# A change to a kernel

A Trainium2 kernel in Tile. Each change is traced through the code before it is run; then its result is given, and at the end why.

## The inputs

From the reference program:

~~~python
D_MODEL = 1024
BATCH = 1
SEQ = 512
DEPTH = 1
CHUNK = 64
Q_BLOCK = 128
ROPE_THETA = 500000.0
EPS = 1e-6
NEG = -1e30
MLA_HEADS = 8
MLA_Q_LORA = 384
MLA_KV_LORA = 256
MLA_NOPE = 64
MLA_ROPE = 32
MLA_V = 64
DSA_HEADS = 8
DSA_HEAD_DIM = 64
DSA_ROT = DSA_HEAD_DIM // 4
IDX_HEADS = 8
IDX_DIM = 64
IDX_ROT = IDX_DIM // 4
DSA_TOPK_MAX = 256
N_GROUPS = 8
EXPERTS_PER_GROUP = 4
N_EXPERTS = N_GROUPS * EXPERTS_PER_GROUP
EXPERT_FF = 256
TOPK_IN_GROUP = 2
IN_SIZES = (
    MLA_Q_LORA,
    MLA_KV_LORA,
    MLA_ROPE,
    DSA_HEADS * DSA_HEAD_DIM,
    DSA_HEADS * DSA_HEAD_DIM,
    DSA_HEADS * DSA_HEAD_DIM,
    IDX_HEADS * IDX_DIM,
    IDX_DIM,
    IDX_HEADS,
    D_MODEL,
    D_MODEL,
)
IN_WIDTH = sum(IN_SIZES)
N_META = 16
CONV_WIDTH = D_MODEL
CONV_KERNEL = 31
RWKV_HEAD = 64
RWKV_HEADS = D_MODEL // RWKV_HEAD
RWKV_WIDTH = RWKV_HEADS * RWKV_HEAD
DECAY_LORA = 64
ICLR_LORA = 64
GATE_LORA = 160
D_FF = 2816
FFN_KERNEL = 3
ALPHA = (2.0 * DEPTH) ** 0.25
def setup_inputs(seed=0):
    out = dict(first_inputs(seed))
    for name, value in second_inputs(seed + 1).items():
        if name != "x":
            out[name + "_2"] = value
    return out
def setup_inputs(seed=0):
    import zlib
    import numpy as np
    out = dict(_drawn_inputs(seed))
    spreads = {}
    factors = {'mla_q_norm_g': 2.944, 'b_router_group': 2.857, 'b_router_expert': 3.609}
    for name, (base, spread) in spreads.items():
        noise = np.random.default_rng([zlib.crc32(name.encode()), seed]).standard_normal(out[name].shape)
        drawn = base * np.exp(spread * noise) if base else spread * noise
        out[name] = __import__('jax').numpy.asarray(drawn.astype(out[name].dtype))
    for name, factor in factors.items():
        out[name] = (out[name] * factor).astype(out[name].dtype)
    return out
~~~

## The kernel

This version passes the check below. Parts that the changes do not touch are left out, as marked.

~~~python
import math
from contextlib import ExitStack
import numpy as np
import concourse.bass as bass
import concourse.tile as tile
from concourse import mybir
from concourse.bass import ds
from concourse._compat import with_exitstack
F32 = mybir.dt.float32
F32R = mybir.dt.float32r
I32 = mybir.dt.int32
AF = mybir.ActivationFunctionType
OP = mybir.AluOpType
PSUM = bass.MemoryType.PSUM
# ... lines 15 to 21 left out
def _constants():
# ... lines 23 to 64 left out
    c["id32"] = np.tile(np.eye(32, dtype=np.float32), (4, 1))
# ... lines 66 to 79 left out
def tile_blocks(ctx: ExitStack, tc: tile.TileContext, a, out, dbg=None):
    nc = tc.nc
    V, A, G, TE, SY = nc.vector, nc.scalar, nc.gpsimd, nc.tensor, nc.sync
# ... lines 83 to 134 left out
        V.tensor_tensor(l, r, h, op=OP.subtract)
# ... lines 136 to 143 left out
    def wtile1(src, kt, n):
        hs, ls = [], []
        step = 1024 // n
        for k0 in range(0, kt, step):
# ... lines 148 to 153 left out
            hs += [h[:, k * n:(k + 1) * n] for k in range(m)]
            ls += [l[:, k * n:(k + 1) * n] for k in range(m)]
        return hs, ls
    def load_w(w, c0, n, kt=8):
        return wtile1(lambda a_, b_, dst: SY.dma_start(dst, kview(w)[:, a_:b_, c0:c0 + n]), kt, n)
    def mm3(o, lh, ll, rh, rl, start, stop):
        TE.matmul(o, lh, rh, start=start, stop=False)
        TE.matmul(o, lh, rl, start=False, stop=False)
        TE.matmul(o, ll, rh, start=False, stop=stop)
# ... lines 163 to 167 left out
        V.tensor_scalar(s, x, mul, eps, op0=OP.mult, op1=OP.add)
# ... lines 169 to 177 left out
        A.activation(y, x, AF.Sqrt, scale=mul, bias=epst[eps][:p])
        V.reciprocal(y, y)
        return y
    def vectors(name, parts):
        n = sum(sum(k for _, k in rows) for rows in parts)
# ... lines 183 to 185 left out
        for rows in parts:
            w = sum(k for _, k in rows)
            r = U("T", "vecr", n=128)
            if any(src.shape[0] % 128 for src, _ in rows):
# ... lines 190 to 204 left out
    (gmix, gq, gkv, gff), _ = vectors("vec1", [[(a["norm_mix_g"][0], 8), (a["mla_q_norm_g"][0], 3),
# ... lines 206 to 208 left out
    HH, HL = ([U("H", n_, F32R)[:, :512] for _ in range(8)] for n_ in ("hh", "hl"))
# ... lines 210 to 249 left out
        V.tensor_tensor(t[0], x1, co, op=OP.mult)
        V.tensor_tensor(t[1], x_2, si, op=OP.mult)
        V.tensor_tensor(t[2], x_2, co, op=OP.mult)
        V.tensor_tensor(t[3], x1, si, op=OP.mult)
# ... lines 254 to 271 left out
    for bp in range(2):
        for s in range(2):
            b = 2 * bp + s
            for i, (ci, c0, c1) in enumerate(((0, 0, 256), (1, 0, 128), (1, 128, 256), (2, 24, 152))):
                j = U("J", "junk")
                A.activation(j[:, :c1 - c0], CN[ci, bp][:, s, c0:c1], AF.Square,
# ... lines 278 to 300 left out
    for bp in range(2):
        for s in range(2):
            b = 2 * bp + s
            for ci, c0, c1, r_ in ((0, 0, 256, rq), (1, 0, 128, rq), (1, 128, 256, rk), (2, 24, 152, rk)):
                v_ = CN[ci, bp][:, s, c0:c1]
                V.tensor_scalar(v_, v_, r_[:, b:b + 1], None, op0=OP.mult)
    cq, ck = [], []
    for lst, gv, f, ci, c0 in ((cq, gq, 0, 0, 0), (cq, gq, 1, 0, 128), (cq, gq, 2, 1, 0),
                               (ck, gkv, 0, 1, 128), (ck, gkv, 1, 2, 24)):
        p = ps("tp")
        for b in range(4):
            TE.transpose(p[:, b * 128:(b + 1) * 128], CN[ci, b // 2][:, b % 2, c0:c0 + 128], ident)
# ... lines 313 to 315 left out
    def heads_fm(c0, tag, name):
        wh, wl = load_w(w_in, c0, 256)
# ... lines 318 to 336 left out
    for bi in (1, 2, 3):
        nk = 128 * (bi + 1)
        sc, wk = (ua.tile([128, nk], F32, name=f"{n_}{bi}") for n_ in ("sc", "wk"))
        for h in range(8):
            if h % 2 == 0:
                pq = [ps("sps", n=nk) for _ in range(2)]
# ... lines 343 to 364 left out
    def attention(bi, qf, kf, v, mask, scale, o_sb):
        nk = 128 * (bi + 1)
        po = ps("po")
        for f in range(2):
            ptbs, ss = [], [ps("sps", n=nk) for _ in range(2)]
# ... lines 370 to 397 left out
    for c0, nn, src in ((0, 8, a["b_router_group"][0]), (8, 32, a["b_router_expert"][0])):
        SY.dma_start(brt[:, c0:c0 + nn], bass.AP(tensor=src.tensor, offset=src.offset, ap=[[0, 128], [1, nn]]))
    cdr = a["conv_dw_2"][0].rearrange("j c -> (j c)")
    (ln_g, ln_b, mus, w0h, a0h, k_k, k_a, r_k, lxg, lxb, cdb, clg, clb, bgh, l1g, l1b, _, _), vec2 = vectors("vec2", [
# ... lines 402 to 409 left out
        V.tensor_scalar(v_, v_, 0.5, None, op0=OP.mult)
    mu1, k_ah, k_a1 = (cp.tile([128, n_], F32, name=f"vec3{i}") for i, n_ in enumerate((27, 8, 8)))
    V.tensor_scalar(mu1, mus, -1.0, 1.0, op0=OP.mult, op1=OP.add)
    V.tensor_scalar(k_ah, k_a, 0.5, None, op0=OP.mult)
# ... lines 414 to 479 left out
    def mla_attn(qkv):
        qT, kT, va = qkv
        o_sb = [U("O", "oa") for _ in range(2)]
# ... lines 483 to 499 left out
    def dsa_attn(qkv):
        qT, kT, vb = qkv
        o_sb = [U("O", "ob") for _ in range(2)]
# ... lines 503 to 540 left out
        V.tensor_tensor(YA[f], py, YA[f], op=OP.mult)
# ... lines 542 to 564 left out
    def logits(bp, c):
# ... lines 566 to 581 left out
        for b in range(2):
            for f in range(2):
                TE.matmul(plg[:, b * 40:(b + 1) * 40], t[:, (2 * b + f) * 128:(2 * b + f + 1) * 128], wrt[:, 2 * c + f],
                          start=(c == 0 and b == 0 and f == 0), stop=(c == 3 and f == 1), skip_group_check=True)
# ... lines 586 to 663 left out
        V.reduce_max(m, v, axis=X)
        o = st(name + "o", n)
        V.tensor_tensor(o, v, m.to_broadcast([128, 4, n]), op=OP.is_equal)
        V.tensor_tensor(o, o, C(down)[:, None, :].to_broadcast([128, 4, n]), op=OP.mult)
        k = st(name + "k", 1)
        V.reduce_max(k, o, axis=X)
        V.tensor_tensor(o, o, k.to_broadcast([128, 4, n]), op=OP.is_equal)
# ... lines 671 to 680 left out
    V.scalar_tensor_tensor(ig2, o1, LOW, ig, op0=OP.mult, op1=OP.add)
# ... lines 682 to 688 left out
    V.tensor_tensor(d4, o1, o2, op=OP.add)
# ... lines 690 to 718 left out
    V.tensor_tensor(ex, gl, gm.to_broadcast([128, 4, 8]), op=OP.subtract)
    A.activation(ex, ex, AF.Exp)
    sg_ = st("sgr", 1)
    V.reduce_sum(sg_, ex, axis=X)
    V.reciprocal(sg_, sg_)
    w1, w2, e2 = st("w1", 1), st("w2", 1), st("e2x", 1)
    V.tensor_tensor(e2, m2, m1, op=OP.subtract)
    A.activation(e2, e2, AF.Exp)
    V.tensor_scalar(w1, e2, 1.0, None, op0=OP.add)
    V.reciprocal(w1, w1)
    V.tensor_tensor(w2, w1, e2, op=OP.mult)
    V.tensor_tensor(w1, w1, sg_, op=OP.mult)
    V.tensor_tensor(w2, w2, sg_, op=OP.mult)
    c4 = st("c4", 4)
    V.tensor_tensor(c4, o1, w1.to_broadcast([128, 4, 4]), op=OP.mult)
    V.tensor_tensor(d4, o2, w2.to_broadcast([128, 4, 4]), op=OP.mult)
    V.tensor_tensor(c4, c4, d4, op=OP.add)
    spread(Cw, c4)
# ... lines 737 to 740 left out
    def gather(pr_, oh):
# ... lines 742 to 752 left out
        for s in range(2):
            hs, e = slice(64 * s, 64 * s + 64), 4 + 2 * pr_ + s
            A.activation(cw[hs, 1:3], pt[hs, e:e + 33:32], AF.Copy)
# ... lines 756 to 770 left out
    def pair(pr_, cw, XG):
        wg, wu, wd = load_pair(pr_) if pr_ else first
        pg = ps("pg")
        for c0, w in ((0, wg), (256, wu)):
            for k in range(8):
                for s in range(2):
                    TE.matmul(pg[s * 64:(s + 1) * 64, c0:c0 + 256], XG[k][:, s * 64:(s + 1) * 64],
# ... lines 778 to 788 left out
            py = ps("py")
# ... lines 790 to 799 left out
    first = load_pair(0)
# ... lines 801 to 813 left out
    with tc.If(nmax > _CAP):
# ... lines 815 to 819 left out
        with tc.For_i(0, E_, 1) as ei:
# ... lines 821 to 827 left out
            for r in range(4):
# ... lines 829 to 837 left out
                for k in range(8):
# ... lines 839 to 844 left out
                    TE.matmul(pg[:, 0:256], xg, wg[k // 2][:, k % 2 * 256:k % 2 * 256 + 256], start=(k == 0), stop=(k == 7), skip_group_check=True)
                    TE.matmul(pg[:, 256:512], xg, wu[k // 2][:, k % 2 * 256:k % 2 * 256 + 256], start=False, stop=(k == 7), skip_group_check=True)
# ... lines 847 to 866 left out
                    py = ps("py")
# ... lines 868 to 876 left out
    def meta_rows():
        mt = [U("T", "meta")[:16] for _ in range(2)]
# ... lines 879 to 916 left out
    gfin = [U("X", "gfin") for _ in range(2)]
# ... lines 918 to 920 left out
    TY = 12
    xl, HH, HL = [], [], []
    def entry_stats(b):
        xl.append([U("A", "xl") for _ in range(2)])
# ... lines 925 to 934 left out
        V.tensor_tensor(s2, s2, sv, op=OP.add)
# ... lines 936 to 940 left out
        A.activation(xl[b][1], xl[b][1], AF.Identity, scale=rn[:, 0:1], bias=rn[:, 1:2])
# ... lines 942 to 981 left out
    def m2ps(n=264):
        return [m1ps()[:, :n] for _ in range(2)]
    def m1ps():
        return pp.tile([128, 512], F32, name="m2", tag="m2", bufs=4)
    def xps():
        return pxy.tile([128, 512], F32, name="x", tag="x", bufs=2)
# ... lines 988 to 1000 left out
    def wcols(w, c0):
        return wtile([(slice(0, 8), slice(0, 128), kview(w)[:, :, c0:c0 + 128])], 8, 128)
# ... lines 1003 to 1051 left out
        A.activation(d, d, AF.Tanh, scale=0.5)
        V.tensor_scalar(d, d, 0.5, 0.5, op0=OP.mult, op1=OP.add)
# ... lines 1054 to 1066 left out
    def c4(t):
        return t.rearrange("p (c t) -> p c t", c=4)
    def c8(t):
        return t.rearrange("p (c t) -> p c t", c=8)
    ARI = [UX("ARI", "ARI", 1024, 2) for _ in range(2)]
    LL = UX("LL", "LL", 2048)
    Q0S = [UX("Q0", "Q0", 256, 2) for _ in range(2)]
    SI = [UX("SI", "SI", 128, 3) for _ in range(3)]
# ... lines 1075 to 1079 left out
    G.memset(LL[64:128], 0.0)
# ... lines 1081 to 1086 left out
    LL = c8(LL)
    def stage_p(j, z):
# ... lines 1089 to 1092 left out
        for q in range(3):
            c0 = R0 + 1024 * q + 128 * j
            wh, wl = wcols(w2, c0)
# ... lines 1096 to 1104 left out
        for p0, c0 in ((0, 0), (64, 128)):
            V.tensor_tensor(lwl[p0:p0 + 64, c0:c0 + 128], lr[p0:p0 + 64, c0:c0 + 128], lwh[p0:p0 + 64, c0:c0 + 128],
# ... lines 1107 to 1117 left out
        for o, lo_, c0 in ((pw, lo_w, 0), (pa, lo_a, 128)):
            for s in range(2):
                cs_ = slice(s * 264, (s + 1) * 264)
                TE.matmul(o[s], lwh[:, c0:c0 + 128], lo_[:, cs_], start=True, stop=False)
                TE.matmul(o[s], lwl[:, c0:c0 + 128], lo_[:, cs_], start=False, stop=True)
# ... lines 1123 to 1125 left out
        A.activation(lw, lw, AF.Copy, scale=-0.5 * math.exp(-0.5), bias=-0.5 * math.exp(-0.5))
# ... lines 1127 to 1129 left out
        A.activation(an, ka, AF.Copy, scale=-0.5, bias=-0.5)
        A.activation(ka, ka, AF.Identity, scale=k_ah[:, jj], bias=k_a1[:, jj])
        z.lw, z.an, z.ka = lw, an, ka
    def stage_x(j, z):
# ... lines 1134 to 1136 left out
        V.tensor_tensor_scan(lw, smask, lw, 0.0, op0=OP.mult, op1=OP.add)
# ... lines 1138 to 1142 left out
        A.activation(iP, lw, AF.Exp, scale=-1.0)
        sq = P1("sq")
        A.activation(sq, k_, AF.Square, scale=k_k[:, jj])
        for s in range(2):
            s_ = slice(s * 264, (s + 1) * 264)
            pn = xps()[:, :264]
# ... lines 1149 to 1152 left out
        BK = [c4(UX("BK", "BK", 512, 2)) for _ in range(2)]
# ... lines 1154 to 1156 left out
        for i in range(2):
            t0 = 16 + 256 * i
            kc = c4(k_[:, t0:t0 + 256])
            V.scalar_tensor_tensor(AR[i][:, :, 3, 1:64], kc[:, :, 1:], k_k[:, jj], c4(P_[:, t0:t0 + 256])[:, :, :63],
                                   op0=OP.mult, op1=OP.mult)
            A.activation(AR[i][:, :, 3, 0:1], kc[:, :, 0:1], AF.Copy, scale=k_k[:, jj])
            V.tensor_tensor(AR[i][:, :, 1], c4(r_[:, t0:t0 + 256]), c4(P_[:, t0:t0 + 256]), op=OP.mult)
# ... lines 1164 to 1168 left out
        V.tensor_tensor(t, t, sq, op=OP.mult)
        k2 = z.ka
        V.tensor_tensor(k2, k_, k2, op=OP.mult)
        for src, o64 in ((t, 0), (k2, 64)):
            for i in range(2):
                t0 = 16 + 256 * i
                V.tensor_tensor(BK[i][:, :, o64:o64 + 64], c4(src[:, t0:t0 + 256]), c4(iP[:, t0:t0 + 256]), op=OP.mult)
            V.tensor_tensor(BK0[:, o64 // 2:o64 // 2 + 16], src[:, 0:16], iP[:, 0:16], op=OP.mult)
        SA = [c8(UX("SA", "SA", 512, 2)) for _ in range(2)]
        QQ = [UX("QQ", "QQ", 1024, 2).rearrange("p (c x n) -> p c x n", c=4, n=64) for _ in range(2)]
        for i in range(2):
            pp_ = [c4(xps()) for _ in range(2)]
            for c in range(4):
                for h in range(2):
                    hs = slice(h * 64, (h + 1) * 64)
                    TE.matmul(pp_[h][:, c], BK[i][hs, c], AR[i][hs, c, 1::2], start=True, stop=True)
            for h in range(2):
                V.tensor_tensor(QQ[i][:, :, 1 + h], pp_[h][:, :, 0:64],
                                C("cmask")[:, None, 64:128].to_broadcast([128, 4, 64]), op=OP.mult)
                V.tensor_tensor(SA[h][:, 4 * i:4 * i + 4], pp_[h][:, :, 64:128],
                                C("cmask")[:, None, 0:64].to_broadcast([128, 4, 64]), op=OP.mult)
            pt = c4(xps())
            for c in range(4):
                TE.transpose(pt[:, c], BK[i][:, c], ident)
            A.activation(QQ[i][:, :, 0::3], pt.rearrange("p c (h n) -> p c h n", h=2), AF.Copy)
        p0 = xps()
        Q0 = z.Q0 = Q0S[j % 2]
        SC0 = S1("SC0")[:64].rearrange("p (h t) -> p h t", h=2)
        for h in range(2):
            p = p0[:64, h * 64:(h + 1) * 64]
            TE.matmul(p, BK0[h * 64:(h + 1) * 64], AR0[h * 64:(h + 1) * 64], start=True, stop=True)
            V.tensor_tensor(SC0[:, h], p, C("cmask0", 64), op=OP.mult)
            A.activation(Q0[:64, 64 + 64 * h:96 + 64 * h], SC0[:, h, 32:64], AF.Copy)
        WV0 = z.WV0 = S1("WV0").rearrange("p (h v) -> p h v", h=2)
        G.memset(WV0[:64], 0.0)
        pv = p0[:, 128:256]
        TE.matmul(pv[0:16, 0:128], v_[:, 0:16], C("cen"), start=True, stop=True)
        A.activation(WV0[32:48], pv[0:16, 0:128].rearrange("p (h v) -> p h v", h=2), AF.Copy)
        pv = c4(xps())
        for c in range(4):
            TE.matmul(pv[:, c], v_[:, 16 + 128 * c:144 + 128 * c], C("cen"), start=True, stop=True)
        for o in range(2):
            A.activation(LL[64:128, o::2, 64:192], pv[o * 64:(o + 1) * 64], AF.Copy)
        V.scalar_tensor_tensor(r_, r_, r_k[:, jj], k2, op0=OP.mult, op1=OP.mult)
        bv = z.bv = UX("bv", "bv", N2, 2)
        for s in range(2):
            pb = xps()
            s_ = slice(s * 264, (s + 1) * 264)
            TE.matmul(pb[:, :264], C("blk"), r_[:, s_], start=True, stop=True)
            V.tensor_tensor(bv[:, s_], pb[:, :264], v_[:, s_], op=OP.mult)
        pt = p0[:, 256:384]
        TE.transpose(pt[:64, 0:128], BK0, ident)
        A.activation(Q0[:64].rearrange("p (x n) -> p x n", n=64)[:, 0::3],
                     pt[:64, 0:128].rearrange("p (h n) -> p h n", h=2), AF.Copy)
        RT = c8(UX("RT", "RT", 1024))
        for i in range(2):
            p = c4(xps())
            for c in range(4):
                TE.transpose(p[:64, c], AR[i][:, c, 3], ident)
            for h in range(2):
                hs = slice(h * 64, (h + 1) * 64)
                A.activation(RT[hs, 4 * i:4 * i + 4, hs], p[:64, :, hs], AF.Copy)
        p = c8(xps())
        for c in range(8):
            for h in range(2):
                TE.matmul(p[h * 64:(h + 1) * 64, c], SA[h][64:128, c], LL[64:128, c, 64 + 64 * h:128 + 64 * h],
                          start=True, stop=True, tile_position=(64, h * 64))
        for h in range(2):
            hs = slice(h * 64, (h + 1) * 64)
            A.activation(RT[hs, :, 64 - h * 64:128 - h * 64], p[hs], AF.Copy)
        p = xps()
        for h in range(2):
            TE.matmul(p[h * 64:(h + 1) * 64, 0:64], SC0[32:64, h], WV0[32:64, h],
                      start=True, stop=True, tile_position=(32, h * 64))
        LV0 = u2.tile([128, 64], F32, name="LV0", bufs=2)
        A.activation(LV0, p[:, 0:64], AF.Copy)
        NX = UX("NX", "NX", 512, 3).rearrange("p (c w t) -> p c w t", c=8, w=2)
        NX0 = S1("NX0")[:, :64].rearrange("p (w t) -> p w t", w=2)
        id32 = C("id32")
        G.memset(NX0[:, 0], 0.0)
        for h in range(2):
            for q in range(2):
                qs, po_ = slice(q * 32, q * 32 + 32), h * 64 + q * 32
                A.activation(NX[po_:po_ + 32, :, 0], SA[h][qs, :, q * 32:q * 32 + 32], AF.Copy)
            V.tensor_copy(NX0[h * 64:h * 64 + 32, 0], SC0[0:32, h, 0:32])
        for st_ in range(5):
            first, last = st_ == 0, st_ == 4
# ... lines 1256 to 1274 stand in the diff
            first, last = st_ == 0, st_ == 3
            w0_, w1_ = int(last), 1 if first else 2
            NT = S1("NT0")[:, :32]
            V.transpose(NT, NX0[:, 0])
            p = p0[:, 64 * st_:64 * st_ + 64].rearrange("p (w t) -> p w t", w=2)
            for q in range(4):
                qs = slice(32 * q, 32 * q + 32)
                TE.matmul(p[qs, w0_:w1_], NT[qs], NX0[qs, w0_:w1_], start=True, stop=True,
                          tile_position=(32 * q, 32 * q))
            nx = S1("NX0")[:, :64].rearrange("p (w t) -> p w t", w=2)
            if first:
                V.tensor_tensor(nx[:, 1], NX0[:, 0], id32, op=OP.add)
            else:
                V.tensor_tensor(nx[:, 1], p[:, 1], NX0[:, 1], op=OP.add)
            if not last:
                A.activation(nx[:, 0], p[:, 0], AF.Copy)
            NX0 = nx
        XT = c8(S2("XT"))
        V.transpose(XT, NX[:, :, 1])
        X64 = c8(UX("X64", "X64", 512))
        No = c8(S2("No"))
        G.memset(X64, 0.0)
        for h in range(2):
            for q in range(2):
                ps_ = slice(h * 64 + q * 32, h * 64 + q * 32 + 32)
                A.activation(X64[ps_, :, q * 32:q * 32 + 32], NX[ps_, :, 1], AF.Copy)
            A.activation(No[h * 64:h * 64 + 32], SA[h][0:32, :, 32:64], AF.Copy)
        p = c8(xps())
        for c in range(8):
            for h in range(2):
                lo, hi = slice(h * 64, h * 64 + 32), slice(h * 64 + 32, h * 64 + 64)
                TE.matmul(p[hi, c, 0:32], No[lo, c], XT[lo, c], start=True, stop=True,
                          tile_position=(h * 64, h * 64 + 32))
        ZT = c8(S2("ZT"))
        for h in range(2):
            hi = slice(h * 64 + 32, h * 64 + 64)
            A.activation(ZT[hi], p[hi, :, 0:32], AF.Copy)
        p = c8(xps())
        for c in range(8):
            for h in range(2):
                lo, hi = slice(h * 64, h * 64 + 32), slice(h * 64 + 32, h * 64 + 64)
                TE.matmul(p[lo, c, 0:32], ZT[hi, c], NX[hi, c, 1], start=True, stop=True,
                          tile_position=(h * 64 + 32, h * 64))
        for h in range(2):
            lo = slice(h * 64, h * 64 + 32)
            A.activation(X64[lo, :, 32:64], p[lo, :, 0:32], AF.Copy)
        p = xps()
        for h in range(2):
            TE.matmul(p[h * 64:h * 64 + 32, 0:64], NX0[h * 64:h * 64 + 32, 1], LV0[h * 64:h * 64 + 32],
# ... lines 1324 to 1338 stand in the diff
                p = c4(xps())
                hc = slice(128 * h, 128 * h + 128)
                for c in range(4):
                    TE.matmul(p[:, c], LL[:, 4 * i + c, hc], QQ[i].rearrange("p c x n -> p c (x n)")[:, c, hc],
                              start=True, stop=True)
                ks, vs = slice(64 * h, 64 * h + 64), slice(64 - 64 * h, 128 - 64 * h)
                V.tensor_tensor(GE[i][ks, :, h], p[ks],
                                AR[i].rearrange("p c x n -> p c (x n)")[ks, :, 64 * h:64 * h + 128], op=OP.add)
                A.activation(GE[i][vs, :, h], p[vs], AF.Copy)
    def stage_y(j, z):
        jj = slice(j, j + 1)
        Yt = u2.tile([128, 576], F32, name="Yt", tag="Y", bufs=3).rearrange("p (c v) -> p c v", c=9)
        for g in range(3):
            p = yps()[:, :384].rearrange("p (c h v) -> p c h v", c=3, h=2)
            for i in range(3):
                c = 3 * g + i - 1
                for h in range(2):
                    if c < 0:
                        TE.matmul(p[:, i, h], z.Q0[:64, 128 * h:128 * h + 128], z.WV0[:64, h], start=True, stop=True)
                    else:
                        TE.matmul(p[:, i, h], z.GE[c // 4][:, c % 4, h], S[:, 64 * h:64 * h + 64], start=True, stop=True)
                if c < 7:
                    S = SI[(c + 1) % 3]
                    pc_ = z.PC[:, c:c + 1] if c >= 0 else z.PC[:, 8:9]
                    V.tensor_scalar(S[0:64, 0:64], p[0:64, i, 0], pc_[0:64], None, op0=OP.mult)
                    A.activation(S[64:128, 64:128], p[64:128, i, 1], AF.Copy, scale=pc_[64:128])
            for h in range(2):
                ts = slice(64 - 64 * h, 128 - 64 * h)
                A.activation(Yt[ts, 3 * g:3 * g + 3], p[ts, :, h], AF.Copy)
        sq = u2.tile([128, 576], F32, name="sqy", tag="Y", bufs=3).rearrange("p (c v) -> p c v", c=9)
        A.activation(sq, Yt, AF.Square)
        vs = u2.tile([128, 9], F32, name="vs", bufs=2)
        V.reduce_sum(vs, sq, axis=X)
        rr = rsqrt(vs, 9, 1.0 / 64, 64e-5)
        V.tensor_tensor(Yt, Yt, rr[:, :, None].to_broadcast([128, 9, 64]), op=OP.mult)
        o = UX("Yo", "orw", N2, 1)
        for c0, c1 in ((0, 1), (1, 9)):
            pt = c8(yps())
            for c in range(c0, c1):
                for h in range(2):
                    hs, ts = slice(64 * h, 64 * h + 64), slice(64 - 64 * h, 128 - 64 * h)
                    TE.matmul(pt[hs, c - c0], Yt[ts, c], ident[ts, ts], start=True, stop=True,
                              tile_position=(64 - 64 * h, 64 * h))
            if c0:
                V.scalar_tensor_tensor(o[:, 16:], pt.rearrange("p c t -> p (c t)"), lxg[:, jj], z.bv[:, 16:],
                                       op0=OP.mult, op1=OP.add)
            else:
                V.scalar_tensor_tensor(o[:, :16], pt[:, 0, :16], lxg[:, jj], z.bv[:, :16], op0=OP.mult, op1=OP.add)
        gh, gl = z.g
        for s in range(2):
            s_ = slice(s * 264, (s + 1) * 264)
            pg = yps()[:, :264]
            mm3(pg, gh[:, :128], gl, lo_g[0][:, s_], lo_g[1][:, s_], True, False)
            TE.matmul(pg, gh[:96, 128:], lo_x[:96, s_], start=False, stop=True)
            V.scalar_tensor_tensor(o[:, s_], o[:, s_], lxb[:, jj], pg, op0=OP.add, op1=OP.mult)
        if j < 7:
            SY.dma_start(ORW[j], o)
        else:
            z.os = CVT("osh", F32R)[:, TY:], CVT("osl", F32R)[:, TY:]
            halve(o[:, TY:], *z.os)
        if dbg:
            dbg(f"orw{j}", o)
    def conv_tile(f):
        wh, wl = wcols(w2, 1024 + 128 * f)
        p = m2ps()
        fm_mm(p, wh, wl, HH, HL)
        th = TH("th")
        for q, t in hv(p, th):
            A.activation(t, q, AF.Tanh, scale=0.5)
        wh, wl = wcols(w2, 128 * f)
        p = m2ps()
        fm_mm(p, wh, wl, HH, HL)
        for q, t in hv(p, th):
            V.scalar_tensor_tensor(t, t, 1.0, q, op0=OP.add, op1=OP.mult)
        cv = CVT("cv")
        with at("t", f):
            V.tensor_scalar(cv[:, TY:], th[:, TY:], cdw[:, f, 30:31], cdb[:, f:f + 1], op0=OP.mult, op1=OP.add)
            for d in range(1, 31):
                lo = max(TY, d)
                V.scalar_tensor_tensor(cv[:, lo:], th[:, lo - d:N2 - d], cdw[:, f, 30 - d:31 - d], cv[:, lo:],
# ... lines 1419 to 1432 left out
    def ln_fm(ts, body, order):
        hs = [[t[:, s * M2:(s + 1) * M2] for t in ts] for s in range(2)]
        rd = [None] * 2
        for step, s in order:
            if step == 0:
                pm = m1ps()[:, :M2]
                for f, t in enumerate(hs[s]):
                    TE.matmul(pm, onesD, t, start=(f == 0), stop=(f == 7))
                for t in hs[s]:
                    V.tensor_tensor(t, t, pm, op=OP.subtract)
            elif step == 1:
                pv = m1ps()[:, :M2]
                for f, t in enumerate(hs[s]):
# ... lines 1446 to 1451 left out
            else:
                for f, t in enumerate(hs[s]):
# ... lines 1454 to 1477 left out
    zs = [Z() for _ in range(8)]
# ... lines 1479 to 1514 left out
        A.activation(t, t, AF.Silu, scale=clg[:, f:f + 1], bias=clb[:, f:f + 1])
# ... lines 1516 to 1541 left out
        V.tensor_tensor(YR[f], sg, YR[f], op=OP.add)
# ... lines 1543 to 1548 left out
    def wo_half(f, s, wh, wl):
        p = m1ps()[:, :M2]
        cs, hs = slice(s * M2, (s + 1) * M2), slice(TY + s * M2, TY + (s + 1) * M2)
# ... lines 1552 to 1554 left out
        V.scalar_tensor_tensor(t, HH[f][:, hs], AL, p, op0=OP.mult, op1=OP.add)
        V.scalar_tensor_tensor(t, HL[f][:, hs], AL, t, op0=OP.mult, op1=OP.add)
    for f0, n in ((0, 1), (1, 1), (2, 1), (3, 1), (4, 1), (5, 1), (6, 2)):
        w = [wcols(a["w_o_2"][0], 128 * f) for f in range(f0, f0 + n)]
        H1 += [U("R", "h1")[:, :TYN] for _ in range(n)]
# ... lines 1560 to 1562 left out
    HH, HL = ([U("H", n_, F32R) for _ in range(8)] for n_ in ("hh", "hl"))
# ... lines 1564 to 1598 left out
    g2, b2 = ([U("R", n_)[:, :512] for _ in range(2)] for n_ in ("g2", "b2"))
# ... lines 1600 to 1619 left out
    for c0, c1 in ((0, 4), (4, 7), (7, 9), (9, 11)):
        if c1 == 11:
            WD = {}
            for k in range(2 * (c1 - c0)):
                for q in range(2):
                    r = TH("wdr")[:, :512]
                    SY.dma_start(r, kd[:, 2 * c0 + k, 512 * q:512 * q + 512])
# ... lines 1627 to 1630 left out
        for c in range(c0, c1):
# ... lines 1632 to 1641 left out
        if c1 < 11:
            for q in range(2):
                pq = [t[:, i] for t in (q2ps(), q2ps()) for i in range(2)]
                for k0 in range(0, nk, 2):
                    kk = 2 * c0 + k0
# ... lines 1647 to 1686 left out
~~~

## The check

Each version is built for the chip and then run in the instruction-level simulator with its race detector on. The run must end, and the outputs must be finite and agree with the reference within bounds. A version can fail by a data race, a semaphore race, a deadlock, NaN or inf, wrong values, a read of memory that it has not written, or a refusal by the build. The simulator fills memory that was never written with NaN and refuses most reads of bytes that still belong to an earlier tile. Tile gives a tile its slot at its first write; tiles of one tag take their slots in the order in which the code first writes them, while other ready work may be reordered; a deadlock over slots is found when the kernel is built. The race detector takes semaphore waits and drains, with what follows from them, as order. Queue order serves between TensorE's matmuls and transposes, except in the row-tile case below; on another engine it does not order a compute instruction's write after an earlier compute instruction's read, whatever the distance. It also counts as data races, when nothing orders them, two engines on one PSUM bank and 32-partition quadrant, reads included; two matmuls from different row tiles of one tiling mode into one bank and quadrant; and two Pool instructions in which different Q7 cores both read or both write the same 16 partitions, the cores being counted from each operand's start partition. A wait on an engine's compute instruction covers its earlier compute instructions. Most reads of SBUF or PSUM bytes last written under another tensor's name are refused, padding included.

## Change 1, to the kernel above

~~~diff
--- before.py
+++ after.py
@@ -1256,19 +1256,28 @@
             w0_, w1_ = int(last), 1 if first else 2
             NT = c8(S2("NT"))
             V.transpose(NT, NX[:, :, 0])
-            p = xps().rearrange("p (c w t) -> p c w t", c=8, w=2)
-            for c in range(8):
-                for q in range(4):
-                    qs = slice(32 * q, 32 * q + 32)
-                    TE.matmul(p[qs, c, w0_:w1_], NT[qs, c], NX[qs, c, w0_:w1_], start=True, stop=True,
-                              tile_position=(32 * q, 32 * q))
+            p = [xps()[:, :256].rearrange("p (c w t) -> p c w t", c=4, w=2) for _ in range(2)]
+            for c in range(0, 8, 2):
+                for one in range(1 if first else 2):
+                    for go in range(2):
+                        for q in range(4):
+                            up_ = 0 if first else go
+                            u, o = (q, (q + up_) % 4) if st_ % 2 else ((q + up_) % 4, q)
+                            us, os_ = slice(32 * u, 32 * u + 32), slice(32 * o, 32 * o + 32)
+                            if one:
+                                TE.matmul(p[go][os_, c // 2, 1], id32[us], NX[us, c + go, 1], start=False, stop=True,
+                                          tile_position=(32 * u, 32 * o), skip_group_check=True)
+                            else:
+                                TE.matmul(p[go][os_, c // 2, w0_:w1_], NT[us, c + go], NX[us, c + go, w0_:w1_],
+                                          start=True, stop=first, tile_position=(32 * u, 32 * o), skip_group_check=True)
             nx = UX("NX", "NX", 512, 3).rearrange("p (c w t) -> p c w t", c=8, w=2)
             if first:
                 V.tensor_tensor(nx[:, :, 1], NX[:, :, 0], id32[:, None, :].to_broadcast([128, 8, 32]), op=OP.add)
+                A.activation(nx[:, 0::2, 0], p[0][:, :, 0], AF.Copy)
+                A.activation(nx[:, 1::2, 0], p[1][:, :, 0], AF.Copy)
             else:
-                V.tensor_tensor(nx[:, :, 1], p[:, :, 1], NX[:, :, 1], op=OP.add)
-            if not last:
-                A.activation(nx[:, :, 0], p[:, :, 0], AF.Copy)
+                A.activation(nx[:, 0::2, w0_:], p[0][:, :, w0_:], AF.Copy)
+                V.tensor_copy(nx[:, 1::2, w0_:], p[1][:, :, w0_:])
             NX = nx
         p0 = xps()
         for st_ in range(4):
@@ -1324,15 +1333,17 @@
                       start=True, stop=True, tile_position=(h * 64, h * 64))
         for h in range(2):
             A.activation(WV0[:32, h], p[h * 64:h * 64 + 32, 0:64], AF.Copy)
+        p = [c4(xps()) for _ in range(2)]
+        for c in range(4):
+            for i in range(2):
+                for h in range(2):
+                    hs, o = slice(h * 64, (h + 1) * 64), 64 * (h ^ i)
+                    TE.matmul(p[i][o:o + 64, c], X64[hs, 2 * c + i], RT[hs, 2 * c + i], start=True, stop=True,
+                              tile_position=(h * 64, o))
         for i in range(2):
-            p = c4(xps())
-            for c in range(4):
-                for h in range(2):
-                    hs = slice(h * 64, (h + 1) * 64)
-                    TE.matmul(p[hs, c], X64[hs, 4 * i + c], RT[hs, 4 * i + c], start=True, stop=True,
-                              tile_position=(h * 64, h * 64))
-            A.activation(LL[0:64, 4 * i:4 * i + 4, 0:128], p[0:64], AF.Copy)
-            V.tensor_copy(LL[0:64, 4 * i:4 * i + 4, 128:256], p[64:128])
+            L_ = LL[0:64, i::2].rearrange("p c (x n) -> p c x n", x=2)
+            A.activation(L_[:, :, i], p[i][0:64], AF.Copy)
+            V.tensor_copy(L_[:, :, 1 - i], p[i][64:128])
         GE = z.GE = [UX("GE", "GE", 1024, 4).rearrange("p (c h n) -> p c h n", c=4, h=2) for _ in range(2)]
         for i in range(2):
             for h in range(2):
~~~

### Trace

1. Hunks in order.
   - Hunk 1, the five-trip `st_` loop: the single PSUM tile `p` becomes two `xps()` tiles, one for even and one for odd chunks. Matmuls take a source quadrant `u` and an output quadrant `o`. The add of the old X becomes an accumulating matmul against `id32`. The evacuation is split by chunk parity between ScalarE and VectorE.
   - Hunk 2, the X64·RT product: two `xps()` tiles are open together, chunk `2c+i` goes to tile `i`, and for `i=1` the output halves are swapped. The copies into `LL[0:64]` are re-indexed.

2. Shapes in hunk 1. `xps()` is `[128, 512]` F32, 2 KiB, one bank. `[:, :256]` splits as c=4, w=2, t=32, which is 256. `c` takes 0, 2, 4, 6, so `c // 2` is 0..3 and `c + go` covers 0..7 once. `nx[:, 0::2, w0_:]` is `[128, 4, 2-w0_, 32]`, which matches `p[0][:, :, w0_:]`. On the last trip `w0_=1` and both sides are `[128, 4, 1, 32]`. These agree.

3. Does the quadrant rotation return to its origin?
   - At `st_=0`, `up_=0` and u=o=q.
   - At `st_=1` with go=1, u=q and o=(q+1)%4, so odd chunks move up one quadrant.
   - At `st_=2`, u=(q+1)%4 and o=q, so they move back.
   - `st_=3` moves up and `st_=4` moves back, so the final odd chunks are unrotated when `V.transpose(XT, NX[:, :, 1])` reads them.

   In between, `V.transpose(NT, NX[:, :, 0])` works in 32×32 blocks, as the Trainium skill's VectorE page states, so NT carries the same rotation as NX. `NT[us, c+go]` and `NX[us, c+go]` therefore belong to the same block. N and X (w=0 and w=1) rotate together in one matmul.

4. Does the accumulation give N·X + X? For `st_=1`, c=0, go=0, q=0, the `one=0` matmul writes columns 0..63 of quadrant 0 with `start=True`. The `one=1` matmul then adds `id32[us].T @ NX[us, 0, 1]`, which is X, to columns 32..63 with `start=False`. `us` and `os_` are computed by the same expression in both, so X lands in the same quadrant as its product.

   Could another `start=True` clear the bits in between? The Trainium skill's PSUM page gives the zero region as the 2 KiB bank times the quadrants written. Between these two come seven `one=0` matmuls: three in other quadrants of `p[0]` and four in `p[1]`. None touches this bank and quadrant. The start for c=2 comes after c=0's add is issued, and it clears bits only, not data; its own columns are 64..127.

   The last trip writes w=1 alone with `start=True` and adds onto it. The first trip has `range(1)`, so no add, and it closes with `stop=first`, which is True. The arithmetic holds.

5. Do two row tiles meet in one bank and quadrant? In `p[0]` quadrant q is always fed by row tile q. In `p[1]` at an odd stage quadrant o is fed only by row tile (o+3)%4, and at an even later stage only by (o+1)%4. The pairing is one to one for all four c and for both `one` values, so queue order from a single row tile covers every repeat.

   Across stages the pairing changes, for instance row tile 3 into quadrant 0 at `st_=1` and row tile 1 at `st_=2`. Each stage takes fresh `xps()` tiles, though. Reuse of the slot waits for the earlier tile's accessors, and its reader (`A.activation` or `V.tensor_copy`) itself waited for all its matmuls. That chain gives semaphore order.

6. Slots: tag `x` has `bufs=2`, and both are now open at once. Is any other `xps()` tile alive then? The earlier `p0` has its last use at `pt = p0[:, 256:384]` and the Q0 activation, before the loop. The tile behind `LV0` is read before the loop too. The second `p0` is taken after the loop. First writes go `p[0]` at go=0 and then `p[1]`, the creation order. The next stage's `p[0]` needs only the previous pair's evacuation, which needs no later matmul. No cycle arises. `pp_` already opens two at once.

7. PSUM engine conflicts in hunk 1: ScalarE reads `p[0]` and VectorE reads `p[1]`, different banks. At `st_=0` ScalarE reads both and VectorE touches neither. Writes to `nx` by the two engines are disjoint, by w at `st_=0` and by chunk parity at the later stages, and the following transpose and matmuls depend on both through tile tracking.

8. Operands: `id32` is `np.tile(np.eye(32), (4, 1))`, 128×32, so `id32[us]` is a 32×32 identity starting at the partition of `NX[us]`. Tile positions such as (96, 0) fit operands at partition 96 and output at partition 0; the tensor engine page allows any (32i, 32j). Is `nx[:, :, 0]`, left unwritten on the last trip, read later? `XT`, the `X64` copies, and `NX[hi, c, 1]` all use index 1. The definition of `C` is among the lines left out, but `id32` already serves as an F32 operand and other `C(...)` tables serve as matmul operands.

9. Hunk 2 by hand. i=0: h=0→o=0, h=1→o=64. i=1: h=0→o=64, h=1→o=0. So in `p[1]` the lower half always comes from row tile 64 and the upper from row tile 0; each half has one source throughout. The output `p[i][o:o+64, c]` is `[64, 128]` and the operands are `X64[hs, 2c+i]` `[64, 64]` and `RT[hs, 2c+i]` `[64, 128]`, within one bank.

   The copies: `p[i][0:64]` holds h=i, and it goes to `L_[:, :, i]`, columns 128i..128i+127 of chunks i, i+2, i+4, i+6. `p[i][64:128]` holds h=1−i and goes to `L_[:, :, 1 - i]`. The old layout put head h in columns 128h, so every chunk and head gets its former place. For c=3, i=1 the chunk is 7, the last index of `i::2`. The split `(x n)` divides the contiguous 256, so it is a plain view.

10. Readers in hunk 2: ScalarE reads partitions 0..63 and VectorE 64..127 of one bank, hence different quadrants, which the PSUM page measured as clean. The VectorE copy from partition 64 to 0 has a single input, so the rule on two SBUF inputs does not apply. The GE loop's first `xps()` waits for `p[0]`'s two readers only. GE then reads all eight chunks of `LL` after both pairs of copies, and those copies need nothing from GE.

11. Weighing. No step left a fault. The riskiest new access is the `start=False` identity matmul into `p[1]` with its rotated quadrant. It is closed by `us` and `os_` being shared with the starting matmul and by one row tile per bank and quadrant in each stage. What risk remains lies in unseen builder checks. The forecast is a pass.

Verdict before the run: it passes the check (chance of passing: 88 in 100).

### Result

The version passed the check. It also gave the right result on a Trainium2 chip.

## Why change 1 passed

A near version failed with a data race:

~~~text
PsumBankConflict: PSUM bank conflict (core 0): PE WRITE(x_9430) and the earlier PE WRITE(x_9430) both use PSUM bank 4, partitions 32-63, and nothing orders them: the earlier instruction is PE instruction #4545 and engine PE is only synchronized with PE instructions through #4527. PSUM collision: two Tensor Engine matmuls from different row tiles (stationary operands at SBUF partitions 32 and 0, tiling mode 32x32) write the same PSUM bank quadrant (partitions 32-63 and 32-63) without ordering. The PE array runs different row tiles of one tiling mode concurrently; on trn2 this is NRT error 1004 (PSUM_COLLISION) at 4 or more fp32 columns per matmul and silently wrong sums at 1-2 columns.
[cut]
~~~

From that version to this one:

~~~diff
--- before.py
+++ after.py
@@ -1257,24 +1257,26 @@
             NT = c8(S2("NT"))
             V.transpose(NT, NX[:, :, 0])
-            p = xps().rearrange("p (c w t) -> p c w t", c=8, w=2)
-            for c0 in (0, 4):
+            p = [xps()[:, :256].rearrange("p (c w t) -> p c w t", c=4, w=2) for _ in range(2)]
+            for c in range(0, 8, 2):
                 for one in range(1 if first else 2):
-                    for i in range(4):
+                    for go in range(2):
                         for q in range(4):
-                            c, go = c0 + i, 0 if first else i
-                            u, o = (q, (q + go) % 4) if st_ % 2 else ((q + go) % 4, q)
+                            up_ = 0 if first else go
+                            u, o = (q, (q + up_) % 4) if st_ % 2 else ((q + up_) % 4, q)
                             us, os_ = slice(32 * u, 32 * u + 32), slice(32 * o, 32 * o + 32)
                             if one:
-                                TE.matmul(p[os_, c, 1], id32[us], NX[us, c, 1], start=False, stop=True,
+                                TE.matmul(p[go][os_, c // 2, 1], id32[us], NX[us, c + go, 1], start=False, stop=True,
                                           tile_position=(32 * u, 32 * o), skip_group_check=True)
                             else:
-                                TE.matmul(p[os_, c, w0_:w1_], NT[us, c], NX[us, c, w0_:w1_], start=True, stop=first,
-                                          tile_position=(32 * u, 32 * o), skip_group_check=True)
+                                TE.matmul(p[go][os_, c // 2, w0_:w1_], NT[us, c + go], NX[us, c + go, w0_:w1_],
+                                          start=True, stop=first, tile_position=(32 * u, 32 * o), skip_group_check=True)
             nx = UX("NX", "NX", 512, 3).rearrange("p (c w t) -> p c w t", c=8, w=2)
             if first:
                 V.tensor_tensor(nx[:, :, 1], NX[:, :, 0], id32[:, None, :].to_broadcast([128, 8, 32]), op=OP.add)
-                A.activation(nx[:, :, 0], p[:, :, 0], AF.Copy)
+                A.activation(nx[:, 0::2, 0], p[0][:, :, 0], AF.Copy)
+                A.activation(nx[:, 1::2, 0], p[1][:, :, 0], AF.Copy)
             else:
-                A.activation(nx[:, :, w0_:], p[:, :, w0_:], AF.Copy)
+                A.activation(nx[:, 0::2, w0_:], p[0][:, :, w0_:], AF.Copy)
+                V.tensor_copy(nx[:, 1::2, w0_:], p[1][:, :, w0_:])
             NX = nx
         p0 = xps()
@@ -1332,15 +1334,15 @@
         for h in range(2):
             A.activation(WV0[:32, h], p[h * 64:h * 64 + 32, 0:64], AF.Copy)
+        p = [c4(xps()) for _ in range(2)]
+        for c in range(4):
+            for i in range(2):
+                for h in range(2):
+                    hs, o = slice(h * 64, (h + 1) * 64), 64 * (h ^ i)
+                    TE.matmul(p[i][o:o + 64, c], X64[hs, 2 * c + i], RT[hs, 2 * c + i], start=True, stop=True,
+                              tile_position=(h * 64, o))
         for i in range(2):
-            p = c4(xps())
-            for c in range(4):
-                for h in range(2):
-                    hs, o = slice(h * 64, (h + 1) * 64), 64 * (h ^ (c % 2))
-                    TE.matmul(p[o:o + 64, c], X64[hs, 4 * i + c], RT[hs, 4 * i + c], start=True, stop=True,
-                              tile_position=(h * 64, o))
-            L4 = LL[0:64, 4 * i:4 * i + 4].rearrange("p (c two) (x n) -> p c (two x) n", two=2, x=2)
-            p = p.rearrange("p (c two) n -> p c two n", two=2)
-            A.activation(L4[:, :, 0::3], p[0:64], AF.Copy)
-            V.tensor_copy(L4[:, :, 1:3], p[64:128])
+            L_ = LL[0:64, i::2].rearrange("p c (x n) -> p c x n", x=2)
+            A.activation(L_[:, :, i], p[i][0:64], AF.Copy)
+            V.tensor_copy(L_[:, :, 1 - i], p[i][64:128])
         GE = z.GE = [UX("GE", "GE", 1024, 4).rearrange("p (c h n) -> p c h n", c=4, h=2) for _ in range(2)]
         for i in range(2):
~~~

What could break most easily is two row tiles meeting in one PSUM bank and 32-partition quadrant. The message and the Trainium skill's PSUM page both give the rule: different row tiles of one tiling mode may not write one bank and quadrant unordered. The check adds that queue order does not serve in that case.

The near version kept one `p` and rotated by `go = i`. At `st_ = 1`, chunk `i = 0` writes quadrant 1 from `u = 1`; at `i = 1`, `q = 0` gives `o = 1` from `u = 0`. These are stationary partitions 32 and 0 into partitions 32-63, tiling mode 32x32, in the message's words; this is the likely pair.

Here `p[go]` gives each rotation its own tile and `c // 2` its columns. In `p[0]` quadrant q is fed only by row tile q. In `p[1]` it is fed only by (o+3)%4 at odd stages and (o+1)%4 at later even stages. The `one` matmul shares `us` and `os_` with its starting matmul, so no second row tile enters.

The 64-row product had the same hazard in the near version through `64 * (h ^ (c % 2))` in one `p`; no message for it is shown, as the printed part of the message names only the 32x32 pair. Now `o = 64 * (h ^ i)` with `p[i]` leaves each half one source.

The trace in hindsight. The forecast was right. Step 5 decided it by pairing row tiles with quadrants per tile; step 9 did the same for the 64-row product. Recounted: seven matmuls lie between the start and its add, and (o+3)%4 and (o+1)%4 hold. Step 8 rested on the left-out definition of `C`. Step 11's doubt about unseen builder checks is settled for the build by the pass, and the chip run also gave the right result.

To carry over. When a change sends matmuls from several row tiles of one tiling mode through shifted output quadrants, list for each PSUM tile which row tile feeds each quadrant, and require one source per bank and quadrant until the tile is read, unless a wait or an explicit drain on TensorE orders the matmuls.
